# A change to a kernel

A Trainium2 kernel in raw Bass. Each change is traced through the code before it is run; then its result is given, and at the end why.

## The inputs

From the reference program:

~~~python
D_MODEL = 1024
BATCH = 1
SEQ = 1024
DEPTH = 2
GRID_W = 64
CTX_LEN = 256
N_EVEN = (DEPTH + 1) // 2
N_ODD = DEPTH // 2
D_FF = -(-(8 * D_MODEL) // (3 * 256)) * 256
NORM_EPS = 1e-6
D_HY = D_MODEL // 2
HY_ORDER = 2
HY_SHORT = 3
HY_EMB = 33
HY_BANDS = (HY_EMB - 1) // 2
HY_FILTER_ORDER = 64
HY_FAST_DECAY = 0.3
HY_SLOW_DECAY = 1.5
HY_TARGET = 1e-2
MLA_HEADS = 8
MLA_NOPE = 64
MLA_ROPE = 32
MLA_V = 64
MLA_Q_RANK = 384
MLA_KV_RANK = 256
MLA_SCALE = (MLA_NOPE + MLA_ROPE) ** -0.5
ROPE_AXIS = MLA_ROPE // 2
ROPE_BASE = 10000.0
Q_BLOCK = 128
EVEN_IN = (HY_ORDER + 1) * D_HY + MLA_Q_RANK + MLA_KV_RANK + MLA_ROPE
EVEN_MIX = D_HY + MLA_HEADS * MLA_V
D_RNN = 1280
RG_BLOCKS = 10
RG_BW = D_RNN // RG_BLOCKS
RG_CONV = 4
RG_C = 8.0
kernel_name = 'hybrid_hyena_mla_rglru_flow_block'
~~~

The reference program's inputs, by name, type and shape:

~~~text
x: float32 [1, 1024, 1024]
c: float32 [1, 1024]
ctx: float32 [1, 256, 1024]
c_ctx: float32 [1024]
ada_w: float32 [2, 1024, 6144]
ada_b: float32 [2, 6144]
norm1_g: float32 [2, 1024]
norm2_g: float32 [2, 1024]
ffn_w_in: float32 [2, 1024, 5632]
ffn_w_out: float32 [2, 2816, 1024]
ev_w_in: float32 [1, 1024, 2208]
hy_short_w: float32 [1, 3, 1536]
hy_short_b: float32 [1, 1536]
hy_w1: float32 [1, 33, 64]
hy_b1: float32 [1, 64]
hy_w2: float32 [1, 64, 64]
hy_b2: float32 [1, 64]
hy_w3: float32 [1, 64, 1024]
hy_freq: float32 [1, 64]
hy_bias: float32 [1, 2, 512]
mla_q_norm_g: float32 [1, 384]
mla_w_uq: float32 [1, 384, 768]
mla_kv_norm_g: float32 [1, 256]
mla_w_ukv: float32 [1, 256, 1024]
mla_qk_g_q: float32 [1, 96]
mla_qk_g_k: float32 [1, 96]
ev_w_out: float32 [1, 1024, 1024]
rg_w_in: float32 [1, 1024, 2560]
rg_conv_w: float32 [1, 4, 1280]
rg_conv_b: float32 [1, 1280]
rg_w_a: float32 [1, 2, 10, 128, 128]
rg_b_a: float32 [1, 2, 1280]
rg_w_x: float32 [1, 2, 10, 128, 128]
rg_b_x: float32 [1, 2, 1280]
rg_lambda: float32 [1, 2, 1280]
rg_w_out: float32 [1, 1280, 1024]
~~~

## The kernel

This version passes the check below. Parts that the changes do not touch are left out, as marked.

~~~python
import math
from contextlib import ExitStack, contextmanager
import numpy as np
import concourse.bass as bass
from concourse import mybir
F32 = mybir.dt.float32
F32R = mybir.dt.float32r
ACT = mybir.ActivationFunctionType
ALU = mybir.AluOpType
AX_X = mybir.AxisListType.X
P = 128
D = 1024
KT = D // P
LAT, CTX = 1024, 256
T = LAT + CTX
NT = T // P
# ... lines 17 to 20 left out
GROUPS = HT // HG
D_HY = 512
CT = D_HY // P
Q_RANK, KV_RANK, ROPE = 384, 256, 32
NOPE, VD, HEADS = 64, 64, 8
QD = NOPE + ROPE
LT = (Q_RANK + KV_RANK) // P
MLA_SCALE = QD ** -0.5
D_RNN = 1280
RT = D_RNN // P
HID_F = 64
EMB = 33
GRID_W = 64
BANK = 512
CHUNKS = {T: [(0, 512), (512, 512), (1024, 256)], LAT: [(0, 512), (512, 512)]}
N_LAT, R_LAT, M_LAT = 1536, 12, 8
N_CTX, R_CTX, M_CTX = 384, 3, 2
ORDER_LAT = [0, 6, 1, 2, 3, 4, 5]
ORDER_CTX = [0, 4]
# ... lines 40 to 53 left out
WS = KT * P
W0 = SS0 + T
S0 = W0 + 2 * WS
X0 = S0 + 4 * WS
H0 = X0 + KT * T
R0 = H0 + 2 * KT * T
END = (229368 - BASE) // 32 * 8
ATT0 = END - 4 * T
# ... lines 62 to 68 stand in the diff
    _at += -(-_len // 8) * 8
assert _at <= SS0
class Phase:
    def __init__(self, name, pairs, uses):
        self.name, self.pairs, self.uses = name, pairs, uses
# ... lines 74 to 84 left out
class Steps:
    def __init__(self, eng, sem):
        self.eng, self.sem, self.n, self.extra = eng, sem, 0, 0
    def __call__(self, ins, lag=0):
        self.n += 1
        ins.then_inc(self.sem, 1)
# ... lines 91 to 96 left out
        before = self.n
# ... lines 98 to 102 left out
class Kernel:
    def __init__(self, nc, ctx, dram):
        self.nc, self.ctx, self.d, self.placed = nc, ctx, dram, {}
        self.bank = ctx.enter_context(nc.psum_tensor("bank", [P, 8, BANK], F32))
        self.acc = [self.bank[:, 3 * s:3 * s + 3, :].rearrange("p b n -> p (b n)") for s in range(2)]
        self.w = [self.at(f"w_raw{s}", W0 + s * WS, [P, WS]) for s in range(2)]
        self.w_hi = [self.at(f"w_hi{s}", S0 + 2 * s * WS, [P, WS], F32R) for s in range(2)]
        self.w_lo = [self.at(f"w_lo{s}", S0 + (2 * s + 1) * WS, [P, WS], F32R) for s in range(2)]
        self.x = self.at("x", X0, [P, KT, T])
        self.h_hi = self.at("h_hi", H0, [P, KT, T], F32R)
        self.h_lo = self.at("h_lo", H0 + KT * T, [P, KT, T], F32R)
        self.ss = self.at("ss", SS0, [P, T])
        self.c = c = {name: self.at("c_" + name, at, [P, n]) for name, (at, n) in CONSTS.items()}
        self.ident, self.ones, self.mods, self.coef = c["ident"], c["ones"], c["mods"], c["coef"]
        self.gains, self.ada_b, self.cc, self.silu_c = c["gains"], c["ada_b"], c["cc"], c["silu_c"]
        self.hy_w, self.hy_b, self.hy_bias, self.mlp = c["hy_w"], c["hy_b"], c["hy_bias"], c["mlp"]
        self.g_lat, self.stat, self.rstd = c["g_lat"], c["stat"], c["rstd"]
        self.rg_w, self.rg_b, self.rg_ba = c["rg_w"], c["rg_b"], c["rg_ba"]
        self.rg_lam, self.rg_sp = c["rg_lam"], c["rg_sp"]
        self.w_full = [self.sem(f"weights_landed{s}") for s in range(2)]
        self.split_hi = [self.sem(f"weights_hi{s}") for s in range(2)]
        self.split_lo = [self.sem(f"weights_lo{s}") for s in range(2)]
        self.half_done, self.hi_ready, self.h_mid = self.sem("half_done"), self.sem("hi_ready"), self.sem("h_mid")
        self.acc_full = [self.sem(f"sums_ready{s}") for s in range(2)]
        self.acc_free = [self.sem(f"sums_read{s}") for s in range(2)]
        self.stat_full, self.ms_ready, self.sd_ready = self.sem("stat_full"), self.sem("ms_ready"), self.sem("sd_ready")
        self.rstd_ready, self.bc_full, self.rr_ready = self.sem("rstd_ready"), self.sem("bc_full"), self.sem("rr_ready")
        self.xr_ready, self.h_ready = self.sem("xr_ready"), self.sem("h_ready")
        self.x_new, self.sq_ready, self.ss_done = self.sem("x_new"), self.sem("sq_ready"), self.sem("ss_done")
        self.sqs = 0
    def at(self, name, word, shape, dt=F32):
        key = (word, tuple(shape), str(dt))
        if key not in self.placed:
            self.placed[key] = self.nc.alloc_sbuf_tensor_at(name, shape, dt, offset=BASE + 4 * word)
        return self.placed[key]
    def sem(self, name):
        return self.ctx.enter_context(self.nc.semaphore(name))
# ... lines 140 to 159 left out
def product(k, e, s, out, kt, rhs, tokens, at=0, stride=P, first=True, last=True, ready=None, base=0):
    for kk in range(kt):
# ... lines 162 to 165 left out
        passes = ((k.w_hi[s], hi), (k.w_hi[s], lo), (k.w_lo[s], hi))
# ... lines 167 to 176 left out
    for kk, s in FIRST_ORDER:
# ... lines 178 to 181 left out
        passes = ((k.w_hi[s], hi), (k.w_hi[s], lo), (k.w_lo[s], hi))
# ... lines 183 to 191 left out
    product(k, e, s, k.acc[s], KT, rhs, tokens, ready=ready, base=base).then_inc(k.acc_full[s], 1)
NORM_TILES = [NT, NT, NT, LAT // P]
class Norm:
    def __init__(self, k, n):
        self.n, self.tiles = n, NORM_TILES[n]
        self.tokens = self.tiles * P
        self.chunks = CHUNKS[self.tokens]
        self.rr = k.at(f"rr{n}", R0 + T, [P, T])
        self.xr = k.at(f"xr{n}", R0 + 2 * T, [P, 2, T])
        self.bcs = sum(len(CHUNKS[t * P]) for t in NORM_TILES[:n])
        self.h_base = n * KT
    def tensor(self, k, e):
        if k.sqs:
            e.wait_ge(k.ss_done, k.sqs)
        for j in range(self.tiles):
            mm = e.matmul(k.bank[:, 6, j:j + 1], k.ss[:, j * P:(j + 1) * P], k.ones[:, 0:1], start=True, stop=True)
        mm.then_inc(k.stat_full, 1)
        e.wait_ge(k.rstd_ready, self.n + 1)
        for c, (c0, n) in enumerate(self.chunks):
            if c == 2:
                e.wait_ge(k.rr_ready, self.bcs + 1)
            for j in range(c0 // P, (c0 + n) // P):
                at = j * P - c0
                mm = e.matmul(k.bank[:, 7 - c % 2, at:at + P], k.rstd[:, j:j + 1].to_broadcast([P, P]), k.ident[:, :],
                              start=True, stop=True)
            mm.then_inc(k.bc_full, 1)
    def vector(self, k, e):
        t = self.tiles
        e.wait_ge(k.stat_full, self.n + 1)
        e.tensor_scalar(k.stat[:, 0:t], k.bank[:, 6, 0:t], 1.0 / D, EPS, ALU.mult, ALU.add).then_inc(k.ms_ready, 1)
        e.wait_ge(k.sd_ready, self.n + 1)
        e.reciprocal(k.rstd[:, 0:t], k.stat[:, 0:t]).then_inc(k.rstd_ready, 1)
        e.wait_ge(k.rr_ready, self.bcs + len(self.chunks))
        def low(kk):
            e.wait_ge(k.hi_ready, self.h_base + kk + 1)
            e.tensor_tensor(k.h_lo[:, kk, 0:self.tokens], self.xr[:, kk % 2, 0:self.tokens],
                            k.h_hi[:, kk, 0:self.tokens].bitcast(F32), ALU.subtract).then_inc(k.h_ready, 1)
        for kk in range(KT):
# ... lines 230 to 236 left out
    def scalar(self, k, e):
# ... lines 238 to 240 left out
        for c, (c0, m) in enumerate(self.chunks):
            e.wait_ge(k.bc_full, self.bcs + c + 1)
            e.activation(self.rr[:, c0:c0 + m], k.bank[:, 7 - c % 2, 0:m], ACT.Copy).then_inc(k.rr_ready, 1)
        for kk in range(KT):
            e.wait_ge(k.xr_ready, self.h_base + kk + 1)
            for who, (c0, c1) in enumerate(((0, LAT), (LAT, T))[:1 + (self.tokens > LAT)]):
                at = (n * 2 + who) * 2 * KT + kk
                half = self.xr[:, kk % 2, c0:c1]
                ins = e.activation(half, half, ACT.Identity, scale=k.coef_a(n, who, kk), bias=k.coef_b(n, who, kk))
            ins.then_inc(k.h_mid, 1)
            e.wait_ge(k.h_mid, self.h_base + kk + 1)
            e.activation(k.h_hi[:, kk, 0:self.tokens], self.xr[:, kk % 2, 0:self.tokens], ACT.Copy
                         ).then_inc(k.hi_ready, 1)
ADA_M = 3
ADA_LOADS = 2 * 48 // ADA_M
class Stream:
    def __init__(self, k):
        words = KT * ADA_M * P
        assert H0 + 30080 + ADA_M * P <= END - words and words <= 4 * WS
        self.w = [k.at(f"ada_w{s}", at, [P, KT, ADA_M * P]) for s, at in enumerate((S0, END - words))]
        self.full = [k.sem(f"ada_landed{s}") for s in range(2)]
        self.sums = [k.sem(f"ada_sums{s}") for s in range(2)]
        self.read = [k.sem(f"ada_read{s}") for s in range(2)]
# ... lines 264 to 270 stand in the diff
        for s in range(2):
            e.dma_start(self.w[s][:, :, :], k.d["ada_w"][s]).then_inc(self.full[s], 16)
        with e.Fori(0, ADA_LOADS // 2 - 1) as i:
            for s in range(2):
                e.wait_ge(self.sums[s], i + 1)
                e.dma_start(self.w[s][:, :, :], k.d["ada_w"][i * 2 + (s + 2)]).then_inc(self.full[s], 16)
    def products(self, k, e, count):
        with e.Fori(0, count) as n:
            i = n + self.made
# ... lines 280 to 294 stand in the diff
        with e.Fori(0, count) as n:
# ... lines 296 to 302 stand in the diff
                             ).then_inc(self.stored[s], 1)
        self.copied += count
    def coefficients(self, k, e, steps):
# ... lines 306 to 308 left out
        bias = k.ada_b[:, :].unsqueeze(2).to_broadcast([P, 96, 2])
        steps(e.tensor_tensor(mods, mods, bias, ALU.add))
        for n in range(4):
            gain = k.gains[:, n * KT:(n + 1) * KT]
            for who in range(2):
                shift = mods[:, 24 * n:24 * n + 8, who]
                scale = mods[:, 24 * n + 8:24 * n + 16, who]
# ... lines 316 to 319 left out
def butterfly_lat(e, steps, x, y, t):
    def add(o, a, b, lag=0):
# ... lines 322 to 326 left out
    def scale(o, a, c, lag=0):
# ... lines 328 to 360 left out
SPREAD_LAT = {0: (0,), 6: (1,), 1: (2, 3), 2: (4, 5), 3: (6, 7), 4: (8, 9), 5: (10, 11)}
SPREAD_CTX = {0: (0,), 4: (2, 3)}
# ... lines 363 to 381 left out
def prologue(k):
# ... lines 383 to 395 left out
    names = ["gains", "ada_b", "hy_w", "hy_b", "hy_bias", "g_lat", "rg_w", "rg_b", "rg_ba", "ones"]
    lam, sp = k.rg_lam, k.rg_sp
    x_landed, vectors_landed, others, win_landed, tab_landed = (k.sem(n) for n in (
        "x_landed", "vectors_landed", "constants_landed", "window_landed", "table_landed"))
# ... lines 400 to 403 left out
    C2 = float(np.float32(TWO_PI - C1))
    C3 = float(np.float32(TWO_PI - C1 - C2))
    MAGIC = 1.5 * 2.0 ** 23
    PI = float(np.nextafter(np.float32(math.pi), np.float32(0)))
# ... lines 408 to 414 stand in the diff
    with nc.Block() as block:
        @block.sync
        def _(e):
            e.dma_start(zin[0:EMB, :], d["filter_z"]).then_inc(landed, 16)
            e.dma_start(w12[0:EMB, 0:HID_F], d["hy_w1"]).then_inc(landed, 16)
            e.dma_start(w12[0:HID_F, HID_F:2 * HID_F], d["hy_w2"]).then_inc(landed, 16)
# ... lines 421 to 426 stand in the diff
            e.dma_start(k.x[:, :, :], d["x"]).then_inc(x_landed, 16)
            e.dma_start(tab[:, :], d["tab_f"]).then_inc(tab_landed, 16)
            for name in names:
# ... lines 430 to 434 left out
        def _(e):
            for s in range(2):
                e.sem_inc(k.acc_free[s], 1)
                e.sem_inc(k.acc_full[s], 1)
            e.wait_ge(landed, 64)
            for c, n in CHUNKS[T]:
                mm = e.matmul(k.acc[0][0:HID_F, c:c + n], w12[0:EMB, 0:HID_F], zin[0:EMB, c:c + n], start=True, stop=True)
            mm.then_inc(mm_full, 1)
            e.wait_ge(silu_ready, 1)
            e.wait_ge(ident_landed, 16)
            e.wait_ge(sin_ready, 1)
            for c, n in CHUNKS[T]:
                mm = e.matmul(k.acc[0][0:HID_F, c:c + n], w12[0:HID_F, HID_F:2 * HID_F], tmp[0:HID_F, c:c + n],
                              start=True, stop=True)
            mm.then_inc(mm_full, 1)
            e.wait_ge(sin_ready, 2)
            e.wait_ge(w3_landed, 16)
            for order in range(2):
# ... lines 453 to 461 left out
                for j in (2 * order, 2 * order + 1):
                    part = jobs[j][0]
                    e.wait_ge(xh_ready, j + 1)
                    residues, spread = (ORDER_LAT, SPREAD_LAT) if part == "lat" else (ORDER_CTX, SPREAD_CTX)
                    for pos, r in enumerate(residues):
# ... lines 467 to 470 left out
                        forward(e, k, tab, xh, r, spread[r], k.bank[:, b, :], k.bank[:, b + 1, :]).then_inc(spec_full, 1)
# ... lines 472 to 475 left out
        def _(e):
# ... lines 477 to 485 left out
            def reduce_angle(sums, n):
                rows = slice(0, HID_F)
# ... lines 488 to 494 left out
                e.tensor_scalar(arg[rows, :], arg[rows, :], PI, -PI, ALU.min, ALU.max).then_inc(arg_ready, 1)
# ... lines 496 to 498 left out
            for order in range(2):
                for t in range(NT):
                    g = order * NT + t
                    e.wait_ge(tile_full, g + 1)
                    e.tensor_tensor(hw[:, t, :], k.bank[:, 6 + g % 2, :], win[:, t, :], ALU.mult).then_inc(hw_ready, 1)
                e.wait_ge(hw_ready, (order + 1) * NT)
# ... lines 505 to 511 left out
                e.sem_inc(xh_ready, 1)
                e.wait_ge(spec_full, before[j + 1])
                butterfly_ctx(e, steps, hw[:, M_LAT:NT], xh)
                e.sem_inc(xh_ready, 1)
            e.wait_ge(others, 16 * len(names))
# ... lines 517 to 524 stand in the diff
            e.wait_ge(decay_steps, 2)
            e.activation(sp[:, 60:80], sp[:, 40:60], ACT.Ln).then_inc(acts, 1)
            for n in range(2):
# ... lines 528 to 534 left out
            for j, (part, order) in enumerate(jobs):
                if part == "lat":
# ... lines 537 to 539 left out
                for pos in range(npos[part]):
# ... lines 541 to 543 left out
                    e.activation(spec[:, 2 * pos:2 * pos + 2, :], k.bank[:, b:b + 2, :], ACT.Copy).then_inc(spec_read, 1)
                    if part == "lat" and pos in (2, 4):
                        ada.copy(k, e, 1)
                e.wait_ge(spec_read, before[j + 1])
                e.dma_start(d["spec_" + part][order], spec[:, 0:2 * npos[part], :]).then_inc(stored, 16)
            ada.copy(k, e, ADA_LOADS // 2 - ada.copied)
# ... lines 550 to 555 stand in the diff
            e.wait_ge(cleared, 1)
            for kk in range(KT):
                e.wait_ge(k.sq_ready, kk + 1)
# ... lines 559 to 561 left out
def even_in(k):
    nc, d, ph = k.nc, k.d, PH["ev_in"]
    norm = Norm(k, 0)
    lat = k.at("lat", R0, [P, LT, T])
    rope = k.at("rope", R0 + 6400, [P, T])
    uc = k.at("uc", R0 + 7680, [P, 2, T])
# ... lines 568 to 572 left out
    with nc.Block() as block:
# ... lines 574 to 584 left out
        def _(e):
# ... lines 586 to 588 left out
            def centres(i, s):
                e.wait_ge(k.acc_full[s], full(i + a0))
                e.wait_ge(uc_free, i * 2 + (s + 1))
                e.activation(uc[:, s, :], k.acc[s][:, 0:T], ACT.Identity, scale=taps[:, i * 2 + s, 1:2],
                             bias=k.hy_b[:, bass.ds(i * 2 + s, 1)]).then_inc(centre, 1)
# ... lines 594 to 597 left out
            for j in range(LT + 1):
# ... lines 599 to 602 left out
                if j < LT:
                    e.activation(lat[:, j, :], k.acc[s][:, 0:T], ACT.Copy).then_inc(k.acc_free[s], 1)
                else:
                    e.activation(rope[0:ROPE, :], k.acc[s][0:ROPE, 0:T], ACT.Copy).then_inc(k.acc_free[s], 1)
        @block.vector
        def _(e):
# ... lines 609 to 612 left out
            with steps.loop(HP, 6) as i:
                for s in range(2):
# ... lines 615 to 617 left out
                    for a, b in ((0, LAT), (LAT, T)):
                        for tap, lo, hi, sh in ((0, a + 1, b, -1), (2, a, b - 1, 1)):
                            ins = e.scalar_tensor_tensor(
# ... lines 621 to 648 left out
def latents(k):
# ... lines 650 to 652 left out
    kT = k.at("kT", X0, [P, HEADS, T])
    qT = k.at("qT", X0 + 10240, [P, HEADS, T])
# ... lines 655 to 663 left out
    at = R0 + 8000
# ... lines 665 to 679 left out
    sums, tr_full = k.sem("m_sums"), k.sem("m_tr")
# ... lines 681 to 687 left out
    with nc.Block() as block:
# ... lines 689 to 755 left out
        def _(e):
# ... lines 757 to 764 left out
            with steps.loop(NT // 2, 48) as i:
                for s in range(2):
                    q, kk_, kr = qb[:, s, :, :], kb[:, s, :, :], k.bank[:, 4 * s + 1, 384:384 + ROPE]
                    e.wait_ge(sums, i * 2 + (s + 1))
                    steps(e.tensor_scalar(st[:, 0:1], k.bank[:, 4 * s, 384:385], 1.0 / Q_RANK, EPS, ALU.mult, ALU.add))
                    e.tensor_scalar(st[:, 1:2], k.bank[:, 4 * s, 386:387], 1.0 / KV_RANK, EPS, ALU.mult, ALU.add).then_inc(ms, 1)
                    e.wait_ge(sd, i * 2 + (s + 1))
                    e.reciprocal(st[:, 4:6], st[:, 2:4]).then_inc(hss, 1)
# ... lines 773 to 794 left out
                    for x, out, tmp1, tmp2, n in ((q[:, :, NOPE:QD], q[:, :, NOPE:QD], t1[:, :, :], t2[:, :, :], HEADS),
# ... lines 796 to 799 left out
                        for a in range(2):
                            pick = lambda y, b: y.rearrange("p h (g c) -> p h g c", g=2)[:, :, :, 8 * b:8 * b + 8]
                            si = sin[:, tile, :].rearrange("p (g c) -> p g c", g=2)[:, :, 8 * a:8 * a + 8]
                            steps(e.tensor_tensor(pick(tmp2, a), pick(x, 1 - a),
                                                  si.unsqueeze(1).to_broadcast([P, n, 2, 8]), ALU.mult), 2 - 2 * a)
                        steps(e.tensor_tensor(out, tmp1, tmp2, ALU.add))
                    e.tensor_copy(kk_[:, :, NOPE:QD], kout[:, :, :].to_broadcast([P, HEADS, ROPE])).then_inc(tok, 1)
                for s in range(2):
                    e.wait_ge(tr_full, i * 2 + (s + 1))
                    e.tensor_copy(kT[0:QD, :, bass.ds(i * 256 + s * P, P)].rearrange("p (b h) c -> p b h c", b=2),
                                  k.bank[0:QD, 4 * s + 2:4 * s + 4, :].rearrange("p b (h c) -> p b h c", c=P)
                                  ).then_inc(freed[s], 1)
def attention(k):
    nc = k.nc
# ... lines 814 to 959 stand in the diff
    xh = [k.at(f"h_xh{h}", at + h * 14 * CH, [P, 14, CH]) for h in range(2)]
    yr = [k.at(f"h_yr{h}", at + h * 14 * CH, [P, 2, 1536]) for h in range(2)]
# ... lines 962 to 965 left out
    cv = [k.at(f"h_cv{h}", at + 26624 + h * M_LAT * CH, [P, 2, LAT]) for h in range(2)]
    z = k.at("h_z", R0, [P, CT, T])
    ti = k.at("h_ti", R0 + 5120, [P, TAB])
    assert R0 + 5120 + TAB <= ATT0 and at + 30720 == R0
    tf = k.at("h_tf", S0, [P, TAB])
    t = [k.at(f"h_t{n}", S0 + TAB + n * CH, [P, CH]) for n in range(4)]
# ... lines 972 to 978 left out
    spread = {"lat": SPREAD_LAT, "ctx": SPREAD_CTX}
# ... lines 980 to 988 left out
    sums = lambda h: k.bank[:, 4 * h:4 * h + 3, :].rearrange("p b n -> p (b n)")
    with nc.Block() as block:
        @block.sync
        def _(e):
# ... lines 993 to 995 left out
            for j, (part, order) in enumerate(JOBS):
                if j:
                    e.wait_ge(sp_read, pb[2 * j])
                e.dma_start(spec[:, 0:2 * len(resid[part]), :], d["spec_" + part][order]).then_inc(spec_in, 16)
# ... lines 1000 to 1005 left out
        def _(e):
            e.wait_ge(landed, 48)
            for pair in pairs:
                for j, part, order, h in pair:
# ... lines 1010 to 1012 left out
                    for m in range(blocks[part]):
                        for c in range(2):
                            tok = tok0[part] + m * P
                            tr = e.transpose(k.bank[:, 4 * h + m // 2, m % 2 * CH + c * P:m % 2 * CH + (c + 1) * P],
# ... lines 1017 to 1027 left out
                for j, part, order, h in pair:
                    e.wait_ge(sp_read, pb[j + 1])
                    for c in range(2):
# ... lines 1031 to 1033 left out
                        for pos, r in enumerate(resid[part]):
                            o = yo[part][r]
                            mm = inverse(e, ti, ys[h], r, pos, c, out[:, o:o + (P if r in (0, 6) else 2 * P)])
# ... lines 1037 to 1151 left out
        ins = e.scalar_tensor_tensor(out=k.x[:, m, a:b], in0=k.acc[s][:, a:b], scalar=gate(m, n),
                                     in1=old[:, m, a:b], op0=ALU.mult, op1=ALU.add)
# ... lines 1154 to 1175 left out
    attT = k.at("attT", ATT0, [P, 4, T])
    sq = k.at("sq_ev", R0 + CT * T, [P, 2, T])
    source = lambda kk: z[:, kk, :] if kk < CT else attT[:, kk - CT, :]
    rows = gate_rows(k, 0, 2)
# ... lines 1180 to 1231 left out
    rows = gate_rows(k, layer, 5)
    half = KT // 2
    in_at = lambda g: (g * 3 + (w0 - 1), g * 6 + (a0 - 4))
    out_at = lambda g: (g * 3 + (w0 + 4), g * 6 + (a0 + 4))
    end = GROUPS - 1
# ... lines 1237 to 1356 left out
    bias = k.rg_ba[:, :].rearrange("p (n g) -> p n g", g=4)
# ... lines 1358 to 1493 left out
    rows = gate_rows(k, 1, 2)
    half = RT // 2
# ... lines 1496 to 1569 left out
    return tuple(np.concatenate(x, axis=1).astype(np.float32) for x in (fwd, inv))
def _filter_constants():
    zs, wins = [], []
    for length, n in ((LAT, N_LAT), (CTX, N_CTX)):
        kk = np.arange(length, dtype=np.float32)
# ... lines 1575 to 1578 left out
        half = length // 2
# ... lines 1580 to 1582 left out
    return (np.ascontiguousarray(np.concatenate(zs, axis=1), dtype=np.float32),
            np.ascontiguousarray(np.concatenate(wins, axis=1), dtype=np.float32))
def _rope_tables():
    row = np.repeat(np.arange(LAT // GRID_W, dtype=np.float32), GRID_W)
# ... lines 1587 to 1596 left out
def _tiles(w, m=P):
    kk, mm = w.shape
# ... lines 1599 to 1609 left out
def layout(inp):
# ... lines 1611 to 1621 left out
    ri = a["rg_w_in"][0].reshape(KT, P, 2, RT, P)
    ri = ri[:, :, ::-1].transpose(3, 2, 1, 0, 4).reshape(RT, 2, P, WS)
# ... lines 1624 to 1636 left out
    o["w_ukv"] = np.ascontiguousarray(a["mla_w_ukv"][0].reshape(2, P, -1).transpose(1, 0, 2))
    o["gq"] = np.ascontiguousarray(np.broadcast_to(a["mla_qk_g_q"][0], (P, QD)))
    o["gk"] = np.ascontiguousarray(np.broadcast_to(a["mla_qk_g_k"][0], (P, QD)))
    o["rg_w"] = np.ascontiguousarray(a["rg_conv_w"][0].T.reshape(RT, P, 4).transpose(1, 0, 2).reshape(P, 40))
    o["rg_b"] = _columns(a["rg_conv_b"][0])
    gw = np.stack([a["rg_w_a"][0], a["rg_w_x"][0]], axis=1)
    o["rg_gw"] = np.ascontiguousarray(gw.transpose(2, 3, 0, 1, 4)).reshape(RT, P, 4, P)
    gb = np.stack([a["rg_b_a"][0], a["rg_b_x"][0]], axis=1).reshape(2, 2, RT, P)
    o["rg_ba"] = np.ascontiguousarray(gb.transpose(3, 2, 0, 1)).reshape(P, 40)
    o["rg_lam"] = np.ascontiguousarray(a["rg_lambda"][0].reshape(2, RT, P).transpose(2, 1, 0)).reshape(P, 20)
    o["tab_f"], o["tab_i"] = _tables()
# ... lines 1648 to 1653 stand in the diff
    dram = {n: nc.dram_tensor("in_" + n, v.shape, mybir.dt.from_np(v.dtype), kind="ExternalInput").ap()
            for n, v in arrays.items()}
    dram["u"] = nc.dram_tensor("u_scratch", (12, P, T), F32, kind="Internal").ap()
    dram["x_kept"] = nc.dram_tensor("x_kept", (P, KT, LAT), F32, kind="Internal").ap()
    dram["spec_lat"] = nc.dram_tensor("spec_lat", (2, P, 14, D_HY), F32, kind="Internal").ap()
    dram["spec_ctx"] = nc.dram_tensor("spec_ctx", (2, P, 4, D_HY), F32, kind="Internal").ap()
    dram["out"] = nc.dram_tensor("out_0", (P, KT, LAT), F32, kind="ExternalOutput").ap()
# ... lines 1661 to 1670 left out
~~~

## The check

Each version is built for the chip and then run in the instruction-level simulator with its race detector on. The run must end, and the outputs must be finite and agree with the reference within bounds. A version can fail by a data race, a semaphore race, a deadlock, NaN or inf, wrong values, a read of memory that it has not written, or a refusal by the build. The simulator fills memory that was never written with NaN and refuses most reads of bytes that still belong to an earlier tile.

## Change 1, to the kernel above

~~~diff
--- before.py
+++ after.py
@@ -62,7 +62,7 @@
 CONSTS = {}
 _at = C0
 for _name, _len in (("ident", P), ("ones", P), ("mods", 2 * 96), ("coef", 4 * 32), ("gains", 4 * KT), ("ada_b", 2 * 48),
-                    ("hy_w", 12 * 3), ("hy_b", 12), ("hy_bias", 8), ("mlp", 3), ("cc", 16), ("silu_c", 16),
+                    ("hy_w", 12 * 3), ("hy_b", 12), ("hy_bias", 8), ("mlp", 3), ("cc", 16), ("silu_c", KT * 32), ("pick", 2),
                     ("g_lat", 5), ("rg_w", 40), ("rg_b", 10), ("rg_ba", 40), ("rg_lam", 20), ("rg_sp", 80),
                     ("stat", 16), ("rstd", 16)):
     CONSTS[_name] = (_at, _len)
@@ -264,7 +264,8 @@
         self.stored = [k.sem(f"ada_stored{s}") for s in range(2)]
         self.columns = [k.sem(f"ada_columns{s}") for s in range(2)]
         self.row = [k.at(f"ada_row{s}", H0 + 28544 + s * ADA_M * P, [P, ADA_M * P]) for s in range(2)]
-        self.out = [k.bank[0:2, 4 + s, 0:ADA_M * P] for s in range(2)]
+        self.group = [[k.bank[32 * j:32 * j + 32, 4 + s, 0:ADA_M * P] for j in range(4)] for s in range(2)]
+        self.out = [k.bank[:, 4 + s, 0:ADA_M * P] for s in range(2)]
         self.turned = [k.bank[:, 4 + s, ADA_M * P:ADA_M * (P + 2)] for s in range(2)]
         self.made = self.copied = 0
     def load(self, k, e):
@@ -280,15 +281,17 @@
             for s in range(2):
                 e.wait_ge(self.full[s], i * 16 + 16)
                 e.wait_ge(self.stored[s], i + 1)
-                for kk in range(KT):
-                    mm = e.matmul(self.out[s], k.silu_c[:, 2 * kk:2 * kk + 2], self.w[s][:, kk, :],
-                                  start=(kk == 0), stop=(kk == KT - 1))
+                for half in range(2):
+                    for j in range(4):
+                        kk = 4 * half + j
+                        mm = e.matmul(self.group[s][j], k.silu_c[:, 32 * kk:32 * kk + 32], self.w[s][:, kk, :],
+                                      start=(half == 0), stop=(half == 1))
                 mm.then_inc(self.sums[s], 1)
             for s in range(2):
                 e.wait_ge(self.read[s], i + 1)
                 for m in range(ADA_M):
-                    tr = e.matmul(self.turned[s][:, 2 * m:2 * m + 2], self.row[s][0:2, m * P:(m + 1) * P],
-                                  k.ident[0:2, 0:2], start=True, stop=True)
+                    tr = e.matmul(self.turned[s][:, 2 * m:2 * m + 2], self.row[s][:, m * P:(m + 1) * P],
+                                  k.c["pick"][:, :], start=True, stop=True)
                 tr.then_inc(self.columns[s], 1)
         self.made += count
     def copy(self, k, e, count):
@@ -296,7 +299,7 @@
             i = n + self.copied
             for s in range(2):
                 e.wait_ge(self.sums[s], i + 1)
-                e.activation(self.row[s][0:2, :], self.out[s], ACT.Copy).then_inc(self.read[s], 1)
+                e.activation(self.row[s][:, :], self.out[s], ACT.Copy).then_inc(self.read[s], 1)
             for s in range(2):
                 e.wait_ge(self.columns[s], i + 1)
                 e.activation(k.mods[:, bass.ds(i * (4 * ADA_M) + 2 * ADA_M * s, 2 * ADA_M)], self.turned[s], ACT.Copy
@@ -408,7 +411,7 @@
     landed, w3_landed, mm_full, arg_ready = k.sem("f_landed"), k.sem("f_w3_landed"), k.sem("f_sums"), k.sem("f_arg")
     sin_ready, steps_sem, tile_full, hw_ready = k.sem("f_sin"), k.sem("f_steps"), k.sem("f_tile"), k.sem("f_hw")
     xh_ready, spec_full, spec_read, stored = k.sem("f_xh"), k.sem("f_spec"), k.sem("f_spec_read"), k.sem("f_stored")
-    silu_ready, ident_landed = k.sem("silu_ready"), k.sem("ident_landed")
+    silu_ready, ident_landed, padded = k.sem("silu_ready"), k.sem("ident_landed"), k.sem("silu_padded")
     npos = {"lat": len(ORDER_LAT), "ctx": len(ORDER_CTX)}
     jobs = [("lat", 0), ("ctx", 0), ("lat", 1), ("ctx", 1)]
     before = [sum(npos[p] for p, _ in jobs[:j]) for j in range(5)]
@@ -421,6 +424,7 @@
             e.dma_start(k.mlp[0:HID_F, :], d["mlp"]).then_inc(landed, 16)
             e.dma_start(k.cc[:, :], d["cc"]).then_inc(vectors_landed, 16)
             e.dma_start(lam[:, :], d["rg_lam"]).then_inc(vectors_landed, 16)
+            e.dma_start(k.c["pick"][:, :], d["pick"]).then_inc(vectors_landed, 16)
             e.dma_start(w3[0:HID_F, :], d["hy_w3"]).then_inc(w3_landed, 16)
             e.dma_start(k.ident[:, :], d["ident"]).then_inc(ident_landed, 16)
             e.dma_start(win[:, :, :], d["window"]).then_inc(win_landed, 16)
@@ -517,8 +521,10 @@
             ada.coefficients(k, e, steps)
         @block.scalar
         def _(e):
-            e.wait_ge(vectors_landed, 32)
-            e.activation(k.silu_c[:, :], k.cc[:, :], ACT.Silu).then_inc(silu_ready, 1)
+            e.wait_ge(vectors_landed, 48)
+            e.wait_ge(padded, 1)
+            e.activation(k.silu_c[:, :].rearrange("p (k w) -> p k w", w=32)[:, :, 0:2],
+                         k.cc[:, :].rearrange("p (k w) -> p k w", w=2), ACT.Silu).then_inc(silu_ready, 1)
             e.activation(sp[:, 0:20], lam[:, :], ACT.Abs).then_inc(acts, 1)
             e.wait_ge(acts, 1)
             e.activation(sp[:, 20:40], sp[:, 0:20], ACT.Exp, scale=-1.0).then_inc(acts, 1)
@@ -550,6 +556,7 @@
             e.wait_ge(stored, 64)
         @block.gpsimd
         def _(e):
+            e.memset(k.silu_c[:, :], 0.0).then_inc(padded, 1)
             for s in range(2):
                 e.sem_inc(ada.stored[s], 1)
             e.memset(k.ss[:, :], 0.0).then_inc(cleared, 1)
@@ -814,146 +821,248 @@
     kT = k.at("kT", X0, [P, HEADS, T])
     qT = k.at("qT", X0 + 10240, [P, HEADS, T])
     v = k.at("v", X0 + 20480, [P, NT, HEADS * VD])
-    att = k.at("att_tok", X0 + 25600, [P, NT, HEADS * VD])
-    assert X0 + 30720 == R0 and R0 + 7712 <= ATT0
-    p = k.at("probs", R0, [P, 2, T])
-    pT = k.at("probsT", R0 + 2560, [P, 2, NT, P])
-    qcur = k.at("qcur", R0 + 5120, [P, 2, T])
-    mx = k.at("mx", R0 + 7680, [P, 2])
-    ng = k.at("ng", R0 + 7688, [P, 2])
-    rs = k.at("rs", R0 + 7696, [P, 2])
-    ri = k.at("ri", R0 + 7704, [P, 2])
+    at = X0 + 25600
+    k_hi, k_lo, q_hi, q_lo = ([k.at(f"a_{name}{n}", at + (4 * n + m) * T, [P, T], F32R) for n in range(2)]
+                              for m, name in enumerate(("khi", "klo", "qhi", "qlo")))
+    assert at + 8 * T == R0 + 5120
+    acc = k.at("a_psum", R0 + 5120, [P, 2, 2, BANK])
+    ctx_raw = k.at("a_ctx_raw", R0 + 7168, [P, CTX])
+    ctx_ri = k.at("a_ctx_ri", R0 + 7424, [P, CTX])
+    mx = k.at("a_mx", R0 + 7680, [P, 2, 16], F32R)
+    ident_r = k.at("a_ident", R0 + 7712, [P, P], F32R)
+    assert R0 + 7840 <= ATT0
+    DEPTH = 7
+    pT = k.at("probsT", S0, [P, DEPTH, BANK])
+    rs = k.at("a_rs", S0 + DEPTH * BANK, [P, BANK])
     attT = k.at("attT", ATT0, [P, 4, T])
-    q_ready, s_full, mx_ready, p_ready = k.sem("a_q"), k.sem("a_scores"), k.sem("a_max"), k.sem("a_p")
-    t_full, t_read, pv_full, pv_out = k.sem("a_t"), k.sem("a_t_read"), k.sem("a_pv"), k.sem("a_out")
-    max_made, inverse_ready = k.sem("a_max_made"), k.sem("a_inverse")
-    aT_full, aT_read = k.sem("a_aT"), k.sem("a_aT_read")
-    N = 2 * NT
-    TURNS = HEADS // 2
-    kinds = [(hp, j, NT, 0) if j < LAT // P else (hp, j, CTX // P, LAT) for hp in range(2) for j in range(NT)]
-    groups = lambda keys: [(g, min(4, keys - g)) for g in range(0, keys, 4)]
-    G = [sum(len(groups(kind[2])) for kind in kinds[:n]) for n in range(N + 1)]
-    assert N % 2 == 0 and G[N] % 2 == 0
-    class Turn:
-        def __init__(self, i):
-            self.i = i
-        def kind(self, n):
-            return kinds[n % N]
-        def head(self, n):
-            return self.i * 2 + (kinds[n % N][0] + 2 * (n // N))
-        def step(self, n):
-            return self.i * N + n
-        def group(self, n):
-            return self.i * G[N] + (G[n % N] + n // N * G[N])
-    def turns(e, body):
-        with e.Fori(0, TURNS - 1) as i:
-            body(Turn(i), False)
-        body(Turn(TURNS - 1), True)
-    flat = lambda n: k.acc[n % 2]
+    hi_ready, lo_ready, edges = k.sem("a_hi"), k.sem("a_lo"), k.sem("a_edges")
+    s_full, mx_done, slot_full, slot_read = k.sem("a_scores"), k.sem("a_max"), k.sem("a_slot"), k.sem("a_slot_read")
+    pv_done, ri_ready, att_done, sum_done = (k.sem("a_" + n) for n in ("pv", "ri", "att", "psum"))
+    UNITS, AHEAD, ADDS = 22, 4, 18
+    MAX_AT = [1, 2, 7, 8, 9, 11, 12, 13, 16, 17]
+    SPREAD_AT = [4, 10, 14, 16, 19]
+    SUMS_AT, REFILL_AT = 4, 16
+    total = HEADS * UNITS
+    unit_slot, row_slot, ctx_slot, sum_slot = {}, {}, {}, {}
+    def next_slot():
+        return len(unit_slot) + len(row_slot) + len(ctx_slot) + len(sum_slot)
+    def key_tile(at):
+        return at // 2 if at < 20 else at - 12
+    def queries(at):
+        return (at % 2 * BANK, BANK) if at < 20 else (LAT, CTX)
+    def slots(own_row, unit, sums, row, context):
+        for p in range(4):
+            own_row(0, p)
+        for u in range(AHEAD):
+            unit(u)
+        own_row(0, 4)
+        for u in range(total):
+            h, at = u // UNITS, u % UNITS
+            if u + AHEAD < total:
+                unit(u + AHEAD)
+            if h and at == SUMS_AT:
+                sums(h - 1)
+            if h + 1 < HEADS and at in SPREAD_AT:
+                row(h + 1, SPREAD_AT.index(at))
+            if at == UNITS - 1:
+                context(h)
+        sums(HEADS - 1)
+    slots(lambda h, p: row_slot.update({(h, p): next_slot()}), lambda u: unit_slot.update({u: next_slot()}),
+          lambda h: sum_slot.update({h: next_slot()}), lambda h, p: row_slot.update({(h, p): next_slot()}),
+          lambda h: ctx_slot.update({h: next_slot()}))
+    slot_bank = lambda n: 3 + n % 3
+    add_of = lambda u: u // UNITS * ADDS + (u % UNITS if u % UNITS < 2 else u % UNITS - 2)
     with nc.Block() as block:
         @block.gpsimd
         def _(e):
-            for h in range(2):
-                e.tensor_copy(qcur[0:QD, h, :], qT[0:QD, h, :]).then_inc(q_ready, 1)
-            with e.Fori(0, TURNS - 1) as i:
-                for hp in range(2):
-                    e.wait_ge(s_full, i * N + (hp * NT + NT))
-                    e.tensor_copy(qcur[0:QD, hp, :], qT[0:QD, i * 2 + (hp + 2), :]).then_inc(q_ready, 1)
+            def high(h):
+                if h >= 2:
+                    e.wait_ge(slot_full, unit_slot[(h - 1) * UNITS - 1] + 1)
+                e.tensor_copy(k_hi[h % 2][0:QD, :], kT[0:QD, h, :]).then_inc(hi_ready, 1)
+                e.tensor_copy(q_hi[h % 2][0:QD, :], qT[0:QD, h, :]).then_inc(hi_ready, 1)
+            high(0)
+            e.tensor_copy(ident_r[:, :], k.ident[:, :]).then_inc(edges, 1)
+            high(1)
+            for h in range(HEADS):
+                for at in range(2, 20):
+                    u, n = h * UNITS + at, h * ADDS + at - 2
+                    part = acc[:, h % 2, at % 2, :]
+                    e.wait_ge(slot_read, unit_slot[u] + 1)
+                    if at < 4:
+                        if h >= 2:
+                            e.wait_ge(slot_full, sum_slot[h - 2] + 1)
+                        e.tensor_tensor(part, pT[:, (u - 2) % DEPTH, :], pT[:, u % DEPTH, :], ALU.add).then_inc(sum_done, 1)
+                    else:
+                        e.wait_ge(sum_done, n - 1)
+                        e.tensor_tensor(part, part, pT[:, u % DEPTH, :], ALU.add).then_inc(sum_done, 1)
+                    if at == REFILL_AT and h + 2 < HEADS:
+                        high(h + 2)
         @block.tensor
         def _(e):
-            e.sem_inc(pv_out, 2)
-            e.sem_inc(t_read, 2)
-            def scores(t, n, chunks):
-                hp, j, keys, k0 = t.kind(n)
-                if j == 0 and chunks[0] == 0:
-                    e.wait_ge(q_ready, t.head(n) + 1)
-                for c in chunks:
-                    m = min(BANK, keys * P - c * BANK)
-                    if m <= 0:
-                        continue
-                    mm = e.matmul(k.bank[:, 3 * (n % 2) + c, 0:m], qcur[0:QD, hp, j * P:(j + 1) * P],
-                                  kT[0:QD, t.head(n), k0 + c * BANK:k0 + c * BANK + m], start=True, stop=True)
-                    if c == (keys * P - 1) // BANK:
-                        mm.then_inc(s_full, 1)
-            def body(t, ends):
-                for n in range(N):
-                    hp, j, keys, k0 = t.kind(n)
-                    ahead = n + 2 < N or not ends
-                    e.wait_ge(p_ready, t.step(n) + 1)
-                    for g, (g0, m) in enumerate(groups(keys)):
-                        e.wait_ge(t_read, t.group(n) + (g + 1))
-                        if g < 2:
-                            e.wait_ge(pv_out, t.step(n) + (g + 1))
-                        for kt in range(g0, g0 + m):
-                            tr = e.transpose(k.bank[:, 6 + (G[n] + g) % 2, (kt - g0) * P:(kt - g0 + 1) * P],
-                                             p[:, n % 2, kt * P:(kt + 1) * P], k.ident[:, :])
-                        tr.then_inc(t_full, 1)
-                        if ahead:
-                            scores(t, n + 2, [g] if g < len(groups(keys)) - 1 else list(range(g, 3)))
-                    e.wait_ge(t_read, t.group(n) + (len(groups(keys)) + 2))
-                    for kt in range(keys):
-                        mm = e.matmul(k.bank[:, 6 + (G[n + 1] - 1) % 2, 256:256 + VD], pT[:, n % 2, kt, :],
-                                      v[:, k0 // P + kt, bass.ds(t.head(n) * VD, VD)],
-                                      start=(kt == 0), stop=(kt == keys - 1))
-                    mm.then_inc(pv_full, 1)
-            scores(Turn(0), 0, [0, 1, 2])
-            scores(Turn(0), 1, [0, 1, 2])
-            turns(e, body)
-            e.wait_ge(pv_out, 2 + N * TURNS)
-            for t in range(NT):
-                if t >= 8:
-                    e.wait_ge(aT_read, t - 7)
-                for f in range(4):
-                    tr = e.transpose(k.bank[:, t % 8, f * P:(f + 1) * P], att[:, t, f * P:(f + 1) * P], k.ident[:, :])
-                tr.then_inc(aT_full, 1)
+            def scores(h, j):
+                e.wait_ge(hi_ready, 2 * h + 2)
+                if h * NT + j:
+                    e.wait_ge(mx_done, h * NT + j)
+                q = q_hi[h % 2][0:QD, j * P:(j + 1) * P]
+                for c, m in CHUNKS[T] if j < 8 else [(LAT, CTX)]:
+                    out = c if j < 8 else 0
+                    mm = e.matmul(k.acc[0][:, out:out + m], q, k_hi[h % 2][0:QD, c:c + m], start=True, stop=True)
+                mm.then_inc(s_full, 1)
+            def free_slot(slot):
+                if slot >= 3:
+                    e.wait_ge(slot_read, slot - 2)
+                return k.bank[:, slot_bank(slot), :]
+            def spread(h, p):
+                e.wait_ge(mx_done, h * NT + 2 * p + 2)
+                out = free_slot(row_slot[h, p])
+                for n in range(2):
+                    j = 2 * p + n
+                    mm = e.matmul(out[:, n * P:(n + 1) * P], mx[:, h % 2, j:j + 1].to_broadcast([P, P]), ident_r[:, :],
+                                  start=True, stop=True)
+                mm.then_inc(slot_full, 1)
+            def transposed(u):
+                h, at = u // UNITS, u % UNITS
+                kt, (q0, m) = key_tile(at), queries(at)
+                e.wait_ge(lo_ready, 2 * h + 2)
+                e.wait_ge(slot_read, row_slot[h, 2 * (at % 2) + 1 if at < 20 else 4] + 1)
+                out = free_slot(unit_slot[u])
+                n = h % 2
+                passes = ((k_hi, q_hi), (k_hi, q_lo), (k_lo, q_hi))
+                for i, (a, b) in enumerate(passes):
+                    mm = e.matmul(out[:, 0:m], a[n][0:QD + 1, kt * P:(kt + 1) * P], b[n][0:QD + 1, q0:q0 + m],
+                                  start=(i == 0), stop=(i == 2))
+                mm.then_inc(slot_full, 1)
+            def values(h, kt):
+                if kt == 0 and h >= 2:
+                    e.wait_ge(att_done, 2 * (h - 2) + 1)
+                for c in range(2):
+                    u = h * UNITS + 2 * kt + c
+                    e.wait_ge(slot_read, unit_slot[u] + 1)
+                    mm = e.matmul(k.bank[64 * c:64 * c + 64, 6 + h % 2, :], v[:, kt, h * VD:(h + 1) * VD], pT[:, u % DEPTH, :],
+                                  start=(kt == 0), stop=(kt == NT - 1))
+                mm.then_inc(pv_done, 1)
+            def context(h):
+                u = h * UNITS + 20
+                e.wait_ge(slot_read, unit_slot[u + 1] + 1)
+                out = free_slot(ctx_slot[h])
+                for n in range(2):
+                    probs = pT[:, (u + n) % DEPTH, 0:CTX]
+                    e.matmul(out[0:64, 0:CTX], v[:, 8 + n, h * VD:(h + 1) * VD], probs, start=(n == 0), stop=(n == 1))
+                    mm = e.matmul(out[64:128, 0:CTX], k.ones[:, 0:64], probs, start=(n == 0), stop=(n == 1))
+                mm.then_inc(slot_full, 1)
+            def row_sums(h):
+                e.wait_ge(sum_done, (h + 1) * ADDS)
+                out = free_slot(sum_slot[h])
+                for c in range(2):
+                    mm = e.matmul(out[64 * c:64 * c + 64, :], k.ones[:, 0:64], acc[:, h % 2, c, :], start=True, stop=True)
+                mm.then_inc(slot_full, 1)
+            for j in range(8):
+                scores(0, j)
+            e.wait_ge(edges, 7)
+            for p in range(4):
+                spread(0, p)
+            for u in range(AHEAD):
+                transposed(u)
+            for j in (8, 9):
+                scores(0, j)
+            spread(0, 4)
+            for u in range(total):
+                h, at = u // UNITS, u % UNITS
+                if u + AHEAD < total:
+                    transposed(u + AHEAD)
+                if h + 1 < HEADS and at in MAX_AT:
+                    scores(h + 1, MAX_AT.index(at))
+                if h and at == SUMS_AT:
+                    row_sums(h - 1)
+                if h + 1 < HEADS and at in SPREAD_AT:
+                    spread(h + 1, SPREAD_AT.index(at))
+                if at < 20 and at % 2:
+                    values(h, at // 2)
+                if at == UNITS - 1:
+                    context(h)
+            row_sums(HEADS - 1)
         @block.vector
         def _(e):
-            def maximum(t, n):
-                keys = t.kind(n)[2]
-                e.wait_ge(s_full, t.step(n) + 1)
-                e.reduce_max(mx[:, n % 2:n % 2 + 1], flat(n)[:, 0:keys * P], AX_X).then_inc(max_made, 1)
-                e.wait_ge(max_made, t.step(n) + 1)
-                e.tensor_scalar(ng[:, n % 2:n % 2 + 1], mx[:, n % 2:n % 2 + 1], -MLA_SCALE, None,
-                                ALU.mult).then_inc(mx_ready, 1)
-            def body(t, ends):
-                for n in range(N):
-                    hp, j, keys, k0 = t.kind(n)
-                    if n + 2 < N or not ends:
-                        maximum(t, n + 2)
-                    e.wait_ge(p_ready, t.step(n) + 1)
-                    e.reciprocal(ri[:, n % 2:n % 2 + 1], rs[:, n % 2:n % 2 + 1]).then_inc(inverse_ready, 1)
-                    e.wait_ge(inverse_ready, t.step(n) + 3)
-                    e.wait_ge(pv_full, t.step(n) + 1)
-                    e.tensor_scalar(att[:, j, bass.ds(t.head(n) * VD, VD)], k.bank[:, 6 + (G[n + 1] - 1) % 2, 256:256 + VD],
-                                    ri[:, n % 2:n % 2 + 1], None, ALU.mult).then_inc(pv_out, 1)
-            e.sem_inc(inverse_ready, 2)
-            maximum(Turn(0), 0)
-            maximum(Turn(0), 1)
-            turns(e, body)
+            def low(h):
+                e.wait_ge(hi_ready, 2 * h + 1)
+                e.tensor_tensor(k_lo[h % 2][0:QD, :], kT[0:QD, h, :], k_hi[h % 2][0:QD, :].bitcast(F32), ALU.subtract
+                                ).then_inc(lo_ready, 1)
+                e.wait_ge(hi_ready, 2 * h + 2)
+                e.tensor_tensor(q_lo[h % 2][0:QD, :], qT[0:QD, h, :], q_hi[h % 2][0:QD, :].bitcast(F32), ALU.subtract
+                                ).then_inc(lo_ready, 1)
+            def maxima(h, first, end):
+                for j in range(first, end):
+                    e.wait_ge(s_full, h * NT + j + 1)
+                    e.reduce_max(mx[:, h % 2, j:j + 1], k.acc[0][:, 0:T if j < 8 else CTX], AX_X).then_inc(mx_done, 1)
+            def normalise(h):
+                own = slice(64 * (h % 2), 64 * (h % 2) + 64)
+                e.wait_ge(slot_read, sum_slot[h] + 1)
+                e.reciprocal(rs[:, :], rs[:, :]).then_inc(ri_ready, 1)
+                e.wait_ge(ri_ready, 2 * h + 1)
+                e.wait_ge(pv_done, (h + 1) * NT)
+                for c in range(2):
+                    rows = slice(64 * c, 64 * c + 64)
+                    ins = e.tensor_tensor(attT[own, h // 2, c * BANK:(c + 1) * BANK], k.bank[rows, 6 + h % 2, :], rs[rows, :],
+                                          ALU.mult)
+                ins.then_inc(att_done, 1)
+            def normalise_ctx(h):
+                own = slice(64 * (h % 2), 64 * (h % 2) + 64)
+                e.wait_ge(slot_read, ctx_slot[h] + 1)
+                e.reciprocal(ctx_ri[0:64, :], ctx_raw[64:128, :]).then_inc(ri_ready, 1)
+                e.wait_ge(ri_ready, 2 * h + 2)
+                e.tensor_tensor(attT[own, h // 2, LAT:T], ctx_raw[0:64, :], ctx_ri[0:64, :], ALU.mult).then_inc(att_done, 1)
+            for n in range(2):
+                e.memset(k_hi[n][96:97, :].bitcast(F32), 1.0).then_inc(edges, 1)
+                e.memset(k_lo[n][96:97, :].bitcast(F32), 0.0).then_inc(edges, 1)
+                e.memset(q_lo[n][96:97, :].bitcast(F32), 0.0).then_inc(edges, 1)
+            low(0)
+            maxima(0, 0, NT)
+            for h in range(HEADS):
+                more = h + 1 < HEADS
+                if more:
+                    low(h + 1)
+                    maxima(h + 1, 0, 2)
+                if h:
+                    normalise(h - 1)
+                if more:
+                    maxima(h + 1, 2, 8)
+                if h:
+                    normalise_ctx(h - 1)
+                if more:
+                    maxima(h + 1, 8, NT)
+            normalise(HEADS - 1)
+            normalise_ctx(HEADS - 1)
         @block.scalar
         def _(e):
-            def exps(t, n):
-                keys = t.kind(n)[2]
-                e.wait_ge(mx_ready, t.step(n) + 1)
-                e.wait_ge(inverse_ready, t.step(n) + 1)
-                e.activation(p[:, n % 2, 0:keys * P], flat(n)[:, 0:keys * P], ACT.Exp, bias=ng[:, n % 2:n % 2 + 1],
-                             scale=MLA_SCALE, accum_out=rs[:, n % 2:n % 2 + 1]).then_inc(p_ready, 1)
-            def body(t, ends):
-                for n in range(N):
-                    keys = t.kind(n)[2]
-                    if n + 1 < N or not ends:
-                        exps(t, n + 1)
-                    e.wait_ge(pv_out, t.step(n) + 1)
-                    for g, (g0, m) in enumerate(groups(keys)):
-                        e.wait_ge(t_full, t.group(n) + (g + 1))
-                        e.activation(pT[:, n % 2, g0:g0 + m, :].rearrange("p a b -> p (a b)"),
-                                     k.bank[:, 6 + (G[n] + g) % 2, 0:m * P], ACT.Copy).then_inc(t_read, 1)
-            exps(Turn(0), 0)
-            turns(e, body)
-            for t in range(NT):
-                e.wait_ge(aT_full, t + 1)
-                e.activation(attT[:, :, t * P:(t + 1) * P], k.bank[:, t % 8, :].rearrange("p (f c) -> p f c", c=P),
-                             ACT.Copy).then_inc(aT_read, 1)
+            def row(h, p):
+                slot = row_slot[h, p]
+                e.wait_ge(slot_full, slot + 1)
+                e.activation(q_hi[h % 2][96:97, 256 * p:256 * (p + 1)], k.bank[96:97, slot_bank(slot), 0:256], ACT.Copy,
+                             scale=-1.0).then_inc(slot_read, 1)
+            def exps(u):
+                slot, (q0, m) = unit_slot[u], queries(u % UNITS)
+                e.wait_ge(slot_full, slot + 1)
+                old = u - DEPTH
+                if old >= 0 and old % UNITS < 20:
+                    e.wait_ge(pv_done, old // UNITS * NT + old % UNITS // 2 + 1)
+                    e.wait_ge(sum_done, add_of(old) + 1)
+                elif old >= 0:
+                    e.wait_ge(slot_full, ctx_slot[old // UNITS] + 1)
+                e.activation(pT[:, u % DEPTH, 0:m], k.bank[:, slot_bank(slot), 0:m], ACT.Exp, scale=MLA_SCALE
+                             ).then_inc(slot_read, 1)
+            def context(h):
+                slot = ctx_slot[h]
+                e.wait_ge(slot_full, slot + 1)
+                if h:
+                    e.wait_ge(att_done, 2 * h)
+                e.activation(ctx_raw[:, :], k.bank[:, slot_bank(slot), 0:CTX], ACT.Copy).then_inc(slot_read, 1)
+            def row_sums(h):
+                slot = sum_slot[h]
+                e.wait_ge(slot_full, slot + 1)
+                if h:
+                    e.wait_ge(att_done, 2 * h - 1)
+                e.activation(rs[:, :], k.bank[:, slot_bank(slot), :], ACT.Copy).then_inc(slot_read, 1)
+            slots(row, exps, row_sums, row, context)
 def hyena(k):
     nc, d = k.nc, k.d
     at, CH = X0, D_HY // 2
@@ -1648,6 +1757,7 @@
     o["filter_z"], o["window"] = _filter_constants()
     o["cos"], o["sin"] = _rope_tables()
     o["ident"] = np.eye(P, dtype=np.float32)
+    o["pick"] = np.ascontiguousarray(np.tile(np.eye(32, 2, dtype=np.float32), (4, 1)))
     o["ones"] = np.ones((P, P), np.float32)
     return o
 def build(nc, arrays):
~~~

### Trace

1. Hunks in order.
 - CONSTS: `silu_c` goes from 16 to 256 words, and `pick` (2 words, padded to 8) is new.
 - Stream: `group[s][j]` is bank 4+s, partitions 32j..32j+31. `out` becomes all 128 partitions.
 - `products`: 4 groups of 2 matmuls each, then a contraction with `pick`. `copy`: full-height `row`.
 - Prologue: semaphore `padded`, a DMA of `pick`, wait 48, a strided Silu, a gpsimd memset.
 - `attention`: rewritten. Banks 0-2 hold scores, 3-5 slots, 6-7 values; there are eleven semaphores, and SBUF at X0+25600..R0+7840 and S0..S0+4096.
 - `layout`: `o["pick"]`.

2. Constants space. The padded list now totals 1296 words, against 1048 before. `assert _at <= SS0` decides, but C0 and SS0 are in left-out lines, so the total cannot be compared. This stays a residual risk.

3. Ada sums. Each group j receives kk=j with start and kk=4+j with stop.
 - Can one start clear another group's bits? The groups interleave in one bank. The Trainium skill's page on PSUM says `first_mm` clears bank × written quadrants, and each group is exactly one quadrant. Closed.
 - Stationary columns 2..31 come from the memset zeros, so rows 32j+2..32j+31 are written with zero, not left unwritten. `pick` is eye(32,2) tiled four times, so `row.T @ pick` adds the four partial sums per column. The value equals the old one.

4. Who writes `silu_c` and `pick` first?
 - gpsimd memsets and increments `padded`; scalar waits for `padded` 1 and for `vectors_landed` 48 (three DMAs, the full count), then writes [128,8,2] and increments `silu_ready`.
 - Tensor waits `silu_ready` before any use, which orders the `pick` DMA too.
 - `row` is reused only after `sums` of the next trip, issued behind the turning matmuls. Closed.

5. Attention placement. k/q tiles: 8·1280 = 10240 words from X0+25600, ending at R0+5120. Then acc 2048, ctx_raw 256, ctx_ri 256, mx 32 and ident_r 128 end at 7840. pT is 7·512 = 3584 and rs 512, ending at S0+4096 = X0. kT, qT and v end at X0+25600. No overlap.

6. Slot order. Tensor: spreads (0,0..3) take slots 0-3, units 0-3 take 4-7, spread (0,4) takes 8.
 - Each trip issues unit u+4, sums at 4, spread, context. `slots` numbers them in exactly this order, and scalar runs the same function.
 - Slot n waits `slot_read` n-2, which means slot n-3 (same bank) has been read. Slot 3 waits 1. Closed for PSUM conflicts in banks 3-5.

7. Scores. `scores(h,j)` waits `mx_done` 10h+j, so banks 0-2 are read before being overwritten. Spread p needs maxima 2p and 2p+1: j=0,1 at trips 1,2 before 4; j=2,3 at 7,8 before 10; 4,5 at 9,11 before 14; 6,7 at 12,13 before 16; 8,9 at 16,17 before 19. Closed.

8. Row 96 of q_hi. Can a unit read it unwritten?
 - Chunk 0 waits for row slot p=1, chunk 1 for p=3, context for p=4; each covers its columns (256 per p).
 - Unit 1 of h+1 issues at trip 19, ahead of spread 4, but needs only p=3 from trip 16.
 - k_hi row 96 is 1; k_lo and q_lo row 96 are 0. All follow `edges` 7, which is the total of six vector and one gpsimd increments. The three products give s - max. The maximum comes from hi·hi only, so the exponent can exceed zero only slightly.

9. Reuse of hi/lo. `high(h)` waits for `slot_full` of the last unit of head h-2, so the k and q reads have ended; matmuls complete in program order by the Trainium skill's TensorE page. `low(h)` waits for `hi_ready`, inheriting that. Scalar's row write for h+1 waits for a spread issued after every unit of h-1. Closed.

10. pT ring, depth 7. `exps(u)` waits for values and the add of u-7.
 - u=8: `pv_done` 1 and `sum_done` 2. Unit 1 is consumed in the add of unit 3, index 1. Correct.
 - Next head's at=5: old is at=20, so it waits for context's `slot_full`. Correct.
 - at=3 of h+1: old is at=18, add index 16, values 9 from trip 19. Correct.

11. Deadlock? After two extra slots at trip 4, unit 9 at trip 5 needs exps(8), which needs values(0) from trip 1 and adds 0-1. Available.
 - gpsimd at at=16 waits for unit 21, issued at trip 17. Its slot minus 3 is unit 19, needing old=12, already added. Trip 16 needs maxima 0..7 only. No cycle.
 - Row sums of h at trip 4 of h+1 need adds 17..19, which follow `high(h+2)`; that is released by unit 21. Vector's `normalise(h)` sits after maxima 0,1 of h+2, whose scores issue at trips 1,2. No cycle.
 - Last head: vector finishes normalise(6), ctx(6), then normalise(7) after the final `row_sums(7)`. Ends.

12. Accumulators. Add at n waits `sum_done` n-1, so the same chunk's previous add has landed. acc of head h waits for sum slot h-2. Values for h>=2 wait `att_done` 2(h-2)+1, that is normalise(h-2), before bank 6+h%2 restarts; c=0 and c=1 take disjoint quadrant pairs. rs waits 2h-1 and ctx_raw waits 2h; vector's order n(0), c(0), n(1)... gives these counts.

13. Mathematics and operands.
 - Key tiles 0..9 serve both latent chunks; tiles 8 and 9 serve context, as before. Context sums arrive in rows 64..127, and the reciprocal moves them to 0..63. `attT[64*(h%2).., h//2]` is the feature order the old transposes made.
 - `normalise` has one PSUM input and one SBUF input. `normalise_ctx` has two SBUF inputs, both starting in quadrant 0. gpsimd touches only SBUF. Outputs shift by whole quadrants.

14. float32r rules. Matmul operands are float32r on both sides: k/q tiles, mx and ident_r; the values and sums products are F32 on both. Does the build object to memsets through `.bitcast(F32)` into float32r tiles, or to reduce_max writing float32r? The Trainium skill does not say. 1.0 and 0.0 are exact, and a maximum accumulates nothing. No printed line shows a refusal.

15. Weighing. The riskiest new access is exp overwriting pT, read by both TensorE and gpsimd; it is closed by the `pv_done`, `sum_done` and context `slot_full` waits in `exps`. What remains is the unseen SS0 bound and the float32r memsets, both matters of build refusal. No failure follows from the printed lines, so the forecast is that the version passes.

Verdict before the run: it passes the check (chance of passing: 77 in 100).

### Result

The version passed the check. It also gave the right result on a Trainium2 chip.

## Why change 1 passed

A near version failed with a data race:

~~~text
RaceCondition: Single-core race (core 0)
WRITE(probsT_2287) without proper synchronization with prior op READ(probsT_2287) which is Pool instruction #54, but this WRITE is only synchronized with Pool instructions through #53.
Prior Instruction I-2301 :  PL TensorTensor wait:S[a_slot_read]>=8 out=[dt.float32@a_psum_2282_set+512:[[2048, 128], [1, 512]]] in=[dt.float32@probsT_2287_set+512:[[3584, 128], [1, 512]], dt.float32@probsT_2287_set+1536:[[3584, 128], [1, 512]]] op=AluOpType.add  update:S[a_psum]++1
[cut]
~~~

From that version to this one:

~~~diff
--- before.py
+++ after.py
@@ -872,5 +872,5 @@
           lambda h: ctx_slot.update({h: next_slot()}))
     slot_bank = lambda n: 3 + n % 3
-    add_of = lambda u: u // UNITS * ADDS + max(0, u % UNITS - 2)
+    add_of = lambda u: u // UNITS * ADDS + (u % UNITS if u % UNITS < 2 else u % UNITS - 2)
     with nc.Block() as block:
         @block.gpsimd
~~~

The new `pT` ring holds seven units, and `exps(u)` overwrites the place of unit `u - DEPTH`, which both TensorE and Pool read. The Pool adds do not consume units one by one. The add at `at` 2 reads units 0 and 2, and the add at 3 reads units 1 and 3. Unit 1 is therefore finished only after the add with index 1.

`exps(8)` overwrites place 8 % 7 = 1. The present `add_of(1)` is 1, so its wait is `sum_done` at least 2. The near version's `max(0, u % UNITS - 2)` gave 0 and a wait for 1, which the first add alone meets.

Its message fits exactly. Pool instruction #54 reads `probsT` at +512 and +1536 (places 1 and 3) and writes `a_psum` at +512. It waits for `a_slot_read` at least 8, which is `unit_slot` 7 of unit 3, plus 1. The WRITE was ordered only through #53. The message does not print the writer, so `exps(8)` on ScalarE is likely.

The rule comes from the code and the message: a compute instruction may rewrite a ring place only once its engine is synchronized with the place's last reader on each reading engine. For `at` of 2 or more both formulas agree. For `at` 0 both give 0, so only `at` 1 was wrong.

The trace in hindsight. The forecast was right. Step 10 decided it: "Unit 1 is consumed in the add of unit 3, index 1", with waits `pv_done` 1 and `sum_done` 2, is exactly the point on which the near version failed, and step 15 named that access as the riskiest. Recounted: constants of 1048 and 1296 words, seven `edges`, eleven semaphores, slots 0 to 8 before the loop, and `att_done` at 2h-1 and 2h.

Step 2 rested on left-out lines for `C0` and `SS0`; the result settles that the assert holds. Step 14 left open the F32 memsets into float32r tiles and `reduce_max` into `mx`; the build accepted both. The chip run gave the right result as well.

To carry over. When a ring buffer is read by an engine that combines several places in one instruction, list for each place the index of the last instruction that reads it. Compare that index with the overwriter's wait, starting with the places folded into the first sums.
